# A change to a kernel

A Trainium2 kernel in Tile. Each change is traced through the code before it is run; then its result is given, and at the end why.

## The inputs

From the reference program:

~~~python
D_MODEL = 1024
BATCH = 1
SEQ = 256
DEPTH = 2
CHUNK = 64
EPS = 1e-6
F_MIN = 1e-6
DKA = 128
HA = D_MODEL // DKA
WA = HA * DKA
HB = 8
DKB = D_MODEL // HB
DVB = 2 * DKB
WB_QK = HB * DKB
WB_V = HB * DVB
ROPE_BASE = 10000.0
RET_GN_EPS = 1e-5
NC = 64
HC = D_MODEL // NC
WC = HC * NC
W_LORA = 64
A_LORA = 64
RWKV_GN_EPS = 64e-5
C_SHIFT = 3 * WC + 2 * W_LORA + 2 * A_LORA
IN_SIZES = (WA, WA, WA, WA, WA,
            WB_QK, WB_QK, WB_V, WB_V,
            C_SHIFT, WC,
            3 * D_MODEL)
IN_OFFSETS = tuple(int(v) for v in np.cumsum(IN_SIZES)[:-1])
N_IN = int(sum(IN_SIZES))
kernel_name = "hybrid_hgrn2_retention_rwkv7_bidir"
_first_inputs = setup_inputs
_narrow_inputs = setup_inputs
~~~

The reference program's inputs, by name, type and shape:

~~~text
x: float32 [1, 256, 1024]
norm_g: float32 [2, 1024]
w_in: float32 [2, 1024, 18688]
hgrn_lb_logits: float32 [2, 2, 1024]
hgrn_norm_g: float32 [2, 8, 128]
ret_norm_g: float32 [2, 8, 256]
ret_norm_b: float32 [2, 8, 256]
rwkv_mu: float32 [2, 2, 3328]
rwkv_w0: float32 [2, 2, 1024]
rwkv_w_lora_b: float32 [2, 2, 64, 1024]
rwkv_a0: float32 [2, 2, 1024]
rwkv_a_lora_b: float32 [2, 2, 64, 1024]
rwkv_k_k: float32 [2, 1024]
rwkv_k_a: float32 [2, 1024]
rwkv_r_k: float32 [2, 1024]
rwkv_ln_g: float32 [2, 16, 64]
rwkv_ln_b: float32 [2, 16, 64]
w_branch_a: float32 [2, 1024, 1024]
w_branch_b: float32 [2, 2048, 1024]
w_branch_c: float32 [2, 1024, 1024]
w_out: float32 [2, 1024, 1024]
final_norm_g: float32 [1024]
~~~

## The kernel

This version passes the check below. Parts that the changes do not touch are left out, as marked.

~~~python
import math
from contextlib import ExitStack
import concourse.bass as bass
import concourse.tile as tile
from concourse import mybir
from concourse._compat import with_exitstack
F32 = mybir.dt.float32
F32R = mybir.dt.float32r
U32 = mybir.dt.uint32
AF = mybir.ActivationFunctionType
ALU = mybir.AluOpType
AX = mybir.AxisListType
L = 2
D = 1024
T = 256
# ... lines 16 to 23 stand in the diff
          ("a0", 16), ("kk", 8), ("ka", 8), ("rk", 8), ("lng", 8), ("lnb", 8))
PO = {}
_o = 0
for _n, _c in _PCOLS:
    PO[_n] = _o
# ... lines 29 to 42 stand in the diff
    for p in range(8):
        r.append((("rk", p), "w_in", 0, [(11264 + 128 * p, 128), (11264 + 1024 + 128 * p, 128)]))
        r.append((("vg", p), "w_in", 0, [(11264 + 2048 + 128 * p, 128), (14592 + 128 * p, 128)]))
    for p in range(4):
        for n, o in (("aff", 1024), ("afb", 2048), ("aq", 0), ("ai", 3072), ("ag", 4096)):
            r.append(((n, p), "w_in", 0, [(o + 256 * p, 256)]))
    for p in range(4):
        r.append((("bq", p), "w_in", 0, [(5120 + 256 * p, 256)]))
        r.append((("bk", p), "w_in", 0, [(6144 + 256 * p, 256)]))
# ... lines 52 to 65 stand in the diff
for _i, _b in enumerate(_blocks()):
# ... lines 67 to 73 stand in the diff
    wp = ctx.enter_context(tc.tile_pool(name="wp", bufs=1))
    ps = ctx.enter_context(tc.tile_pool(name="ps", bufs=1, space=bass.MemoryType.PSUM))
# ... lines 76 to 82 stand in the diff
    ident = cc("ident")
    eo = CO["eps"][0]
    EPS = {v: C[:, eo + i:eo + i + 1] for i, v in enumerate((1e-6, 1e-12, 1e-5, 64e-5))}
    P_ = []
    for l in range(L):
# ... lines 88 to 93 stand in the diff
    for l in range(L):
        d = keep.tile([128, 26 + 8 + 8 + 32], F32, name=f"dp{l}")
# ... lines 96 to 106 left out
    mx = keep.tile([128, 16], F32, name="lbmx")
    sm = keep.tile([128, 16], F32, name="lbsm")
# ... lines 109 to 114 left out
    for l in range(L):
        V.tensor_mul(lb[:, l], lb[:, l], sm)
    V.tensor_add(lb[:, 1], lb[:, 0], lb[:, 1])
    V.tensor_sub(lb[:, 1], lb[:, 1], lb[:, 0])
# ... lines 119 to 156 stand in the diff
    def sigmoid_of_exp(t):
        G.tensor_scalar(t, t, EMAX, None, op0=ALU.min)
        S.activation(t, t, AF.Ln, bias=1.0)
        S.activation(t, t, AF.Exp, scale=-1.0)
    def rsqrt(o, i, eps, scale=1.0):
        S.activation(o, i, AF.Ln, bias=EPS[eps], scale=scale)
        S.activation(o, o, AF.Exp, scale=-0.5)
    def silu_from(pool, src, shape, tag, tmp, bufs=1, tb=1):
        g = pool.tile(shape, F32, tag=tag, bufs=bufs, name=tag)
        s = pool.tile(shape, F32, tag=tmp, bufs=tb, name=tmp)
        S.activation(s, src, AF.Exp, scale=-1.0)
        S.copy(g, src)
        sigmoid_of_exp(s)
        G.tensor_mul(g, g, s)
        return g
    def norm_T(l, xs, pool):
        ss = pool.tile([128, 2], F32, tag="n_ss", bufs=1, name="n_ss")
        rs = pool.tile([128, 2], F32, tag="n_rs", bufs=1, name="n_rs")
        xn = pool.tile([128, 2, D], F32, tag="n_xn", bufs=1, name="n_xn")
        for t in range(2):
            S.activation(xn[:, t], xs[:, t], AF.Square, accum_out=ss[:, t:t + 1])
        rsqrt(rs, ss, 1e-6, scale=1.0 / D)
# ... lines 179 to 185 stand in the diff
                    PE.transpose(o[:, j, t * 128:(t + 1) * 128], xn[:, t, k * 128:(k + 1) * 128], ident)
            for j in range(2):
# ... lines 188 to 192 left out
    pers = {}
    def c_setup(pool):
        def zero(name, shape):
# ... lines 196 to 216 stand in the diff
        S.activation(t, src, AF.Copy, scale=DP[l][:, ft:ft + 1])
        V.scalar_tensor_tensor(t[:, 1:T], src[:, 0:T - 1], P_[l][:, mu + ft:mu + ft + 1], t[:, 1:T],
                               op0=ALU.mult, op1=ALU.add)
        V.scalar_tensor_tensor(t[:, 0:T - 1], src[:, 1:T], P_[l][:, mu + 26 + ft:mu + 27 + ft], t[:, 0:T - 1],
                               op0=ALU.mult, op1=ALU.add)
        return t
# ... lines 223 to 226 left out
        S.activation(cw, cw, AF.Exp, scale=-2.0)
# ... lines 228 to 230 left out
    def c_prep(l, p, codes, pool):
        st = {}
        pr = P_[l]
# ... lines 234 to 321 stand in the diff
        s1 = dr.tile([4, 8, 32, 32], F32, tag="s1", name="s1")
        for hb in range(4):
            b = hb % 2
            for d in range(2):
                nc.sync.dma_start(s1[hb, 4 * d:4 * d + 4].rearrange("u j i -> j u i"),
                                  Z[d][32 * hb:32 * hb + 32, :, 5, 32 * b:32 * b + 32])
# ... lines 328 to 411 stand in the diff
        V.tensor_mul(of, o[:, 0], sq)
# ... lines 413 to 419 stand in the diff
        ex = pool.tile([128, 2, 2, T], F32, tag="s_0", bufs=1, name="a_ex")
        for d, n in enumerate(("aff", "afb")):
            o = proj(l, (n, p))
            S.activation(ex[:, :, d], o, AF.Exp, scale=-1.0)
        kqs = pool.tile([128, 2, 3, T], F32, tag="a_kq", bufs=1, name="a_kq")
        lf = pool.tile([128, 2, 2, T], F32, tag="s_1", bufs=1, name="a_lf")
        G.tensor_scalar(ex, ex, EMAX, None, op0=ALU.min)
        S.activation(lf, ex, AF.Ln, bias=1.0)
        kk = kqs[:, :, 0:3:2]
        S.activation(kk, lf, AF.Exp, scale=-1.0)
# ... lines 430 to 441 left out
        sq = pool.tile([128, 2, T], F32, tag="s_tmp", bufs=1, name="s_tmp")
        S.activation(sq, pq, AF.Exp, scale=-1.0)
# ... lines 444 to 453 left out
    def a_head(l, hd, le, kq, v, g, pool, ydst):
        bb = pool.tile([128, 514], F32, tag="a_bb", bufs=1, name="a_bb")
        V.tensor_tensor_scan(bb[:, 0:256], cc("r128"), le[:, 0], 0.0, ALU.mult, ALU.add)
        V.tensor_tensor_scan(bb[:, 511:255:-1], cc("r128"), rev(le[:, 1]), 0.0, ALU.mult, ALU.subtract)
        b2 = bb[:, 0:512].rearrange("p (d t) -> p d t", d=2)
        br = bb.rearrange("p (d t) -> p d t", d=2)
        pt = pool.tile([128, 4, 128], F32, tag="s_p", bufs=1, name="a_pt")
        def halves(ap, s):
            return ap.rearrange("p d (n h s) -> p d n h s", h=2, s=s)
        def pairs(e, s):
# ... lines 464 to 470 stand in the diff
        V.tensor_scalar(ng, b2[:, 1, 128:129], -1.0, None, op0=ALU.mult)
        S.activation(e[:, 0, 128:256], b2[:, 0, 128:256], AF.Exp)
        S.activation(e[:, 1, 0:128], b2[:, 1, 0:128], AF.Exp, scale=-1.0)
        S.activation(e[:, 0, 0:128], b2[:, 0, 0:128], AF.Exp, scale=-1.0, bias=b2[:, 0, 127:128])
        S.activation(e[:, 1, 128:256], b2[:, 1, 128:256], AF.Exp, bias=ng)
        sl = pairs(e, 128)
        o = ps.tile([128, 2, 128], F32, tag="ab", bufs=PB["ab"], name="a_p")
# ... lines 478 to 481 left out
        for s in (64, 32, 16, 8):
            n = 128 // s
            e = pool.tile([128, 2, T], F32, tag="s_e", bufs=2, name="a_e")
            e5, b5 = halves(e, s), halves(b2, s)
# ... lines 486 to 490 left out
            o = ps.tile([128, 2, 128], F32, tag="ab", bufs=PB["ab"], name="a_p")
# ... lines 492 to 502 left out
        S.activation(e2, e, AF.Exp, scale=-1.0)
# ... lines 504 to 506 left out
        ks = pool.tile([128, T], F32, tag="a_ks", bufs=1, name="a_ks")
        G.tensor_add(ks, kq[:, 0], kq[:, 2])
        for m, a, b in (("mlt", e2[:, 0], e[:, 0]), ("mgt", e[:, 1], e2[:, 1]), ("ident", ks, kq[:, 1])):
            o = ps.tile([128, 2, 128], F32, tag="ab", bufs=PB["ab"], name="a_p")
            for t in range(2):
                r = slice(128 * t, 128 * t + 128)
                PE.matmul(o[:, t], a[:, r], b[:, r], start=True, stop=True)
            V.copy_predicated(diag, mask(m), o)
        o = ps.tile([128, 2, T], F32, tag="ab", bufs=PB["ab"], name="a_o")
        p4 = pt.rearrange("p (j i) k -> p j (i k)", j=2)
# ... lines 517 to 523 stand in the diff
        c = PO["hg"] + hd
# ... lines 525 to 535 stand in the diff
            S.copy(qk[:, i], proj(l, (n, p)))
# ... lines 537 to 542 left out
        for h in range(2):
            hd = 2 * p + h
            o = proj(l, ("bv", hd), tok=True)
            v = pool.tile([128, 2, T], F32, tag="s_v", bufs=1, name="b_v")
# ... lines 547 to 553 stand in the diff
                PE.matmul(o[:, t], qk[:, 1, h, 128 * t:128 * t + 128], qk[:, 0, h], start=True, stop=True)
            pm = pool.tile([128, 2, T], F32, tag="s_p", bufs=1, name="b_pm")
            V.tensor_mul(pm, o, gt)
            o = ps.tile([128, 2, T], F32, tag="ab", bufs=PB["ab"], name="b_o")
# ... lines 558 to 561 left out
            rs = pool.tile([128, 2], F32, tag="b_rs", bufs=2, name="b_rs")
# ... lines 563 to 570 left out
            o = ps.tile([128, 2, T], F32, tag="ab", bufs=PB["ab"], name="b_t")
# ... lines 572 to 575 left out
            for j in range(2):
                c = 2 * hd + j
                V.tensor_scalar(y[:, j], o[:, j], P_[l][:, PO["rg"] + c:PO["rg"] + c + 1],
# ... lines 579 to 620 stand in the diff
            V.tensor_add(xs[:, :, r], xs[:, :, r], o)
        return xs
    def final_norm(xs, pool):
        gb = pool.tile([128, D], F32, name="f_g")
        nc.sync.dma_start(gb, fng.to_broadcast([128, D]))
        ss = pool.tile([128, 2], F32, name="f_ss")
        rs = pool.tile([128, 2], F32, name="f_rs")
# ... lines 628 to 634 left out
    x_src = x.rearrange("(t p) d -> p t d", p=128)
    for l in range(layers):
        with tc.tile_pool(name=f"np{l}", bufs=1) as npool:
# ... lines 638 to 665 stand in the diff
                x_src = xd
            elif layers == L:
                final_norm(xs, pool)
            else:
# ... lines 670 to 676 stand in the diff
    put("ident", np.eye(128))
    bones = (i[:, None] // 64 == i[None, :] // 64).astype(np.float64)
    put("bones", bones)
    put("cent", np.eye(128) - bones / 64)
    put("ones", np.ones((128, 128)))
    r, j = (i % 64)[:, None], np.arange(64)[None, :]
    put("masku", np.concatenate([r <= j, j < r, r <= j, r < j], 1))
    put("istack", r == j)
    t = np.arange(256)
    put("r128", np.broadcast_to(t % 128 != 0, (128, 256)))
    put("r64", np.broadcast_to(np.arange(512) % 64 != 0, (128, 512)))
    inv = 10000.0 ** (-np.arange(0, 128, 2, dtype=np.float32) / np.float32(128))
    ang = (t.astype(np.float32)[:, None] * inv.astype(np.float32)[None, :]).astype(np.float64).T
    put("cos", np.concatenate([np.cos(ang), np.cos(ang)], 0))
    put("sin", np.concatenate([-np.sin(ang), np.sin(ang)], 0))
    jj, ii = i[:, None], i[None, :]
    for s in (32, 16, 8):
        put(f"m{s}", (jj // (2 * s) == ii // (2 * s)) & (jj // s != ii // s))
    put("mlt", (jj // 8 == ii // 8) & (jj < ii))
    put("mgt", (jj // 8 == ii // 8) & (jj > ii))
    for n, v in enumerate((1e-6, 1e-12, 1e-5, 64e-5)):
        c[:, CO["eps"][0] + n] = v
    ln = np.log1p(-np.exp2(-5.0 - np.arange(8, dtype=np.float64)))
# ... lines 700 to 719 stand in the diff
    for l in range(L):
        parts = {
            "norm_g": a["norm_g"][l], "lb": a["hgrn_lb_logits"].reshape(-1), "hg": a["hgrn_norm_g"][l].reshape(-1),
# ... lines 723 to 727 left out
        for n, c in _PCOLS:
            pp[l, :, PO[n]:PO[n] + c] = tiles(parts[n])
    lora = np.zeros((L, 8, 128, 4, 128), np.float32)
# ... lines 731 to 738 stand in the diff
    import concourse.bacc as _bacc
    import concourse.tile as _tile
# ... lines 741 to 744 left out
    for name, v in _pack(inputs).items():
        v = _np.ascontiguousarray(v)
# ... lines 747 to 753 stand in the diff
~~~

## The check

Each version is built for the chip and then run in the instruction-level simulator with its race detector on. The run must end, and the outputs must be finite and agree with the reference within bounds. A version can fail by a data race, a semaphore race, a deadlock, NaN or inf, wrong values, a read of memory that it has not written, or a refusal by the build. The simulator fills memory that was never written with NaN and refuses most reads of bytes that still belong to an earlier tile. Tile gives a tile its slot at its first write; tiles of one tag take their slots in the order in which the code first writes them, while other ready work may be reordered; a deadlock over slots is found when the kernel is built.

## Change 1, to the kernel above

~~~diff
--- before.py
+++ after.py
@@ -16,8 +16,14 @@
 NIN = 18688
 KT = D // 128
 NBLK = 93
-WS = (3, 2)
-PB = {"pj": 2, "c": 3, "s": 2, "ab": 1}
+WS = (512, 512)
+TOK = ("ai", "bv", "wo")
+PB = {"pj": 3, "c": 3, "s": 1, "ab": 1}
+LA, ZB, YB, SB = 2, 4, 3, 4
+FILL = {-1: ("A0",), 0: ("A1",), 1: ("A2",), 2: ("A3",), 3: ("B0",), 4: ("B1",), 5: ("B2",), 6: ("B3",)}
+FILL = {k: [(n[0], int(n[1])) for n in v] for k, v in FILL.items()}
+RW = (3, 3, 3)
+TG, YR = 3, 1
 KAPPA = math.exp(-0.5)
 EMAX = 1.8e19
 _PCOLS = (("norm_g", 8), ("lb", 32), ("hg", 8), ("rg", 16), ("rb", 16), ("mu", 52), ("w0", 16),
@@ -29,14 +35,16 @@
     _o += _c
 NP = _o
 _CCOLS = (("ident", 128), ("bones", 128), ("cent", 128), ("ones", 128), ("masku", 256), ("istack", 64),
-          ("r128", 256), ("r64", 512), ("cos", 256), ("sin", 256),
-          ("m32", 128), ("m16", 128), ("m8", 128), ("mlt", 128), ("mgt", 128), ("eps", 8))
+          ("r128", 256), ("r64", 512), ("eps", 8), ("hot", 4))
 CO = {}
 _o = 0
 for _n, _c in _CCOLS:
     CO[_n] = (_o, _o + _c)
     _o += _c
 NCST = _o
+for _i, _n in enumerate(("m32", "m16", "m8", "mlt", "mgt")):
+    CO[_n] = (NCST + 128 * _i, NCST + 128 * _i + 128)
+CO["cos"], CO["sin"] = (NCST + 640, NCST + 896), (NCST + 896, NCST + 1152)
 BK = {}
 def _blocks():
     r = [("codes", "w_in", 0, [(11264 + 3072, 256)])]
@@ -52,14 +60,13 @@
         for h in (2 * p, 2 * p + 1):
             r.append((("bv", h), "w_in", 0, [(7168 + 256 * h, 256)]))
             r.append((("bg", h), "w_in", 0, [(9216 + 256 * h, 256)]))
-    for b in range(4):
-        c = 256 * b
-        for m in range(3):
+    for m in range(3):
+        for b in range(4):
+            c = 256 * b
             r.append((("mg", m, b), "w_in", 0, [(15616 + 1024 * m + c, 256)]))
-        r.append((("wa", b), "w_branch_a", 0, [(c, 256)]))
-        r.append((("wb0", b), "w_branch_b", 0, [(c, 256)]))
-        r.append((("wb1", b), "w_branch_b", 1024, [(c, 256)]))
-        r.append((("wc", b), "w_branch_c", 0, [(c, 256)]))
+            for n, w, r0 in ((("wa", "w_branch_a", 0),), (("wb0", "w_branch_b", 0), ("wb1", "w_branch_b", 1024)),
+                             (("wc", "w_branch_c", 0),))[m]:
+                r.append(((n, b), w, r0, [(c, 256)]))
     for b in range(4):
         r.append((("wo", b), "w_out", 0, [(256 * b, 256)]))
     return r
@@ -67,7 +74,7 @@
     BK[_b[0]] = _i
 assert len(BK) == NBLK
 @with_exitstack
-def trunk(ctx: ExitStack, tc, x, wb, pp, lora, cst, gtab, winit, fng, out, parts="ABCT", layers=L, dbg=None):
+def trunk(ctx: ExitStack, tc, x, wb, pp, lora, cst, gtab, fng, out, parts="ABCT", layers=L, dbg=None):
     nc = tc.nc
     V, S, G, PE = nc.vector, nc.scalar, nc.gpsimd, nc.tensor
     keep = ctx.enter_context(tc.tile_pool(name="keep", bufs=1))
@@ -76,7 +83,7 @@
     dr = ctx.enter_context(tc.tile_pool(name="dr", bufs=2, space=bass.MemoryType.DRAM))
     S.preload_act_table_set("natural_log_exp_and_others")
     C = keep.tile([128, NCST], F32, name="cst")
-    nc.sync.dma_start(C, cst)
+    nc.sync.dma_start(C, cst[:, 0:NCST])
     def cc(n):
         a, b = CO[n]
         return C[:, a:b]
@@ -88,6 +95,10 @@
         t = keep.tile([128, NP], F32, name=f"pp{l}")
         nc.sync.dma_start(t, pp[l])
         P_.append(t)
+    turn = {}
+    def ring(pool, shape, dt, tag, n, name):
+        i = turn[tag] = (turn.get(tag, -1) + 1) % n
+        return pool.tile(shape, dt, tag=f"{tag}{i}", bufs=1, name=name)
     h_hi = keep.tile([128, KT, T], F32R, name="h_hi")
     h_lo = keep.tile([128, KT, T], F32R, name="h_lo")
     DP = []
@@ -119,38 +130,38 @@
     V.tensor_sub(lb[:, 0], lb[:, 0], lb[:, 0])
     V.tensor_scalar(omlb, lb, -1.0, 1.0, op0=ALU.mult, op1=ALU.add)
     def load_w(l, key):
-        his, los = [], []
+        W = []
         for h in range(2):
-            raw = wp.tile([128, 4, 256], F32, tag="wr", bufs=4, name="wr")
+            raw = ring(wp, [128, 1024], F32, "wr", RW[0], "wr")
             nc.sync.dma_start(raw, wb[2 * (l * NBLK + BK[key]) + h])
-            hi = wp.tile([128, 4, 256], F32R, tag="wh", bufs=3, name="wh")
+            hi = ring(wp, [128, 1024], F32R, "wh", RW[1], "wh")
             S.copy(hi, raw)
-            lo = wp.tile([128, 4, 256], F32R, tag="wl", bufs=3, name="wl")
+            lo = ring(wp, [128, 1024], F32R, "wl", RW[2], "wl")
             n = WS[h]
             V.tensor_sub(lo[:, 0:n], raw[:, 0:n], hi[:, 0:n].bitcast(F32))
-            if n < 4:
-                G.tensor_sub(lo[:, n:4], raw[:, n:4], hi[:, n:4].bitcast(F32))
-            his += [hi[:, k] for k in range(4)]
-            los += [lo[:, k] for k in range(4)]
-        return his, los
+            if n < 1024:
+                G.tensor_sub(lo[:, n:], raw[:, n:], hi[:, n:].bitcast(F32))
+            W.append((hi, lo))
+        return W
     def feat_mm(o, W, f, h, first=True, last=True):
-        (whi, wlo), (hhi, hlo) = W, h
+        whi, wlo = (t.rearrange("p (k c) -> p k c", c=128) for t in W[f])
+        hhi, hlo = h
         n = 0
         for k in range(KT):
             for a, b in ((whi, hhi), (whi, hlo), (wlo, hhi)):
-                PE.matmul(o, a[k][:, f * 128:(f + 1) * 128], b[:, k, :],
-                          start=(first and n == 0), stop=(last and n == 3 * KT - 1))
+                PE.matmul(o, a[:, k], b[:, k, :], start=(first and n == 0), stop=(last and n == 3 * KT - 1))
                 n += 1
     def tok_mm(o, W, t, h):
-        (whi, wlo), (hhi, hlo) = W, h
+        hhi, hlo = h
         n = 0
         for k in range(KT):
+            whi, wlo = (w.rearrange("p (k c) -> p k c", c=256)[:, k % 4] for w in W[k // 4])
             for a, b in ((hhi, whi), (hlo, whi), (hhi, wlo)):
-                PE.matmul(o, a[:, k, t * 128:(t + 1) * 128], b[k], start=(n == 0), stop=(n == 3 * KT - 1))
+                PE.matmul(o, a[:, k, t * 128:(t + 1) * 128], b, start=(n == 0), stop=(n == 3 * KT - 1))
                 n += 1
     def proj(l, key, tok=False):
         W = load_w(l, key)
-        o = ps.tile([128, 2, 256], F32, tag="pj", bufs=PB["pj"], name="pj")
+        o = ring(ps, [128, 2, 256], F32, "pj", PB["pj"], f"p_{key if key == 'codes' else key[0]}")
         for f in range(2):
             (tok_mm if tok else feat_mm)(o[:, f], W, f, (h_hi, h_lo))
         return o
@@ -179,7 +190,7 @@
         for t in range(2):
             V.tensor_scalar(xn[:, t], xs[:, t], rs[:, t:t + 1], None, op0=ALU.mult)
         for k2 in range(KT // 2):
-            o = ps.tile([128, 2, 256], F32, tag="pj", bufs=PB["pj"], name="pj")
+            o = ring(ps, [128, 2, 256], F32, "pj", PB["pj"], "pj")
             for j in range(2):
                 k = 2 * k2 + j
                 for t in range(2):
@@ -196,21 +207,16 @@
             t = pool.tile(shape, F32, name=name)
             G.memset(t, 0.0)
             pers[name] = t
-        for n in ("KI", "abd", "bbd", "kbd", "vtbd"):
+        for n in ("abd", "bbd", "kbd", "vtbd"):
             zero(n, [128, 4, 128])
         for n in ("w32", "a21"):
             zero(n, [128, 8, 128])
-        for i in range(3):
-            zero(f"qp{i}", [128, 2, 128])
+        zero("qp", [128, 4, 2, 128])
+        zero("W", [128, 8, 32])
         for i in range(2):
-            zero(f"st{i}", [128, 128])
-        G.tensor_copy(pers["KI"][:, :, 64:128], cc("istack")[:, None, :].to_broadcast([128, 4, 64]))
-    cnt = {"qp": 0, "st": 0}
+            zero(f"mk{i}", [128, 3, 2, 128])
     def rev(ap):
         return ap[:, ::-1]
-    def zpair(zc, n):
-        return bass.AP(
-            tensor=zc.tensor, offset=zc.offset, ap=[list(zc.ap[0]), [64, n], [384, 2], [1, 64]])
     def shift(l, src, ft, pool, tag, bufs=1):
         t = pool.tile([128, T], F32, tag=tag, bufs=bufs, name=tag)
         mu = PO["mu"]
@@ -234,88 +240,80 @@
         def col(n, i):
             return pr[:, PO[n] + i:PO[n] + i + 1]
         o1 = proj(l, ("rk", p))
-        r = shift(l, o1[:, 0], p, pool, "c_r")
-        k = shift(l, o1[:, 1], 8 + p, pool, "c_k")
+        r = shift(l, o1[:, 0], p, pool, "c_r", 2)
+        k = shift(l, o1[:, 1], 8 + p, pool, "c_k", 2)
         o2 = proj(l, ("vg", p))
-        v = shift(l, o2[:, 0], 16 + p, pool, "c_v")
-        st["g"] = silu_from(pool, o2[:, 1], [128, T], "c_g", "c_tmp", bufs=2, tb=3)
-        sq = pool.tile([128, T], F32, tag="c_tmp", bufs=3, name="c_sq")
+        v = shift(l, o2[:, 0], 16 + p, pool, "c_v", LA + 1)
+        st["g"] = silu_from(pool, o2[:, 1], [128, T], "c_g", "c_tmp", bufs=LA + 1, tb=2)
+        sq = pool.tile([128, T], F32, tag="c_tmp", bufs=2, name="c_sq")
         S.activation(sq, k, AF.Square, scale=col("kk", p))
-        pk = ps.tile([128, 2, 256], F32, tag="c", bufs=PB["c"], name="c_pk")
-        PE.matmul(pk[:, 0], cc("bones"), sq, start=True, stop=True)
-        rsqrt(sq, pk[:, 0], 1e-12)
+        pk = ps.tile([128, 256], F32, tag="c", bufs=PB["c"], name="c_pk")
+        PE.matmul(pk, cc("bones"), sq, start=True, stop=True)
+        rsqrt(sq, pk, 1e-12)
         nkk = pool.tile([128, T], F32, tag="c_nkk", bufs=1, name="c_nkk")
         V.scalar_tensor_tensor(nkk, k, DP[l][:, 26 + p:27 + p], sq, op0=ALU.mult, op1=ALU.mult)
-        lt = pool.tile([128, 4, 128], F32, tag="c_lt", bufs=1, name="c_lt")
+        lt = pool.tile([128, 4, 128], F32, tag="c_uu", bufs=1, name="c_lt")
         nc.sync.dma_start(lt, lora[l, p])
-        xw = pool.tile([128, 4, T], F32, tag="c_xw", bufs=1, name="c_xw")
+        xs = pool.tile([128, 2, 520], F32, tag="c_xw", bufs=1, name="c_xw")
+        xw = [xs[:, i, 0:512].rearrange("p (d t) -> p d t", d=2) for i in range(2)]
         for i in range(2):
             o = ps.tile([128, 2, 256], F32, tag="c", bufs=PB["c"], name="c_lo")
             for d in range(2):
                 PE.matmul(o[:, d], lt[:, 2 * i + d], codes[i], start=True, stop=True)
             for d in range(2):
                 c = 42 + 16 * i + 8 * d + p
-                S.activation(xw[:, 2 * i + d], rev(o[:, d]) if d else o[:, d], AF.Exp, scale=-1.0, bias=DP[l][:, c:c + 1])
-        sigmoid_of_exp(xw)
+                S.activation(xw[i][:, d], rev(o[:, d]) if d else o[:, d], AF.Exp, scale=-1.0, bias=DP[l][:, c:c + 1])
+        sigmoid_of_exp(xs[:, :, 0:512])
         ep = pool.tile([128, 2, T], F32, tag="c_ep", bufs=1, name="c_ep")
-        V.tensor_tensor_scan(ep.rearrange("p d t -> p (d t)"), cc("r64"), xw[:, 0:2].rearrange("p d t -> p (d t)"),
+        V.tensor_tensor_scan(ep.rearrange("p d t -> p (d t)"), cc("r64"), xs[:, 0, 0:512],
                              0.0, ALU.mult, ALU.add)
-        em = pool.tile([128, 8, 65], F32, tag="c_em", bufs=1, name="c_em")
+        em = xs[:, 0].rearrange("p (c t) -> p c t", t=65)
         G.memset(em[:, :, 0:1], 1.0)
         S.activation(em[:, :, 1:65], ep.rearrange("p d (c t) -> p (d c) t", t=64), AF.Exp, scale=-KAPPA)
         S.activation(ep, ep, AF.Exp, scale=KAPPA)
-        a = xw[:, 2:4]
+        a = xw[1]
         uu = pool.tile([128, 2, T], F32, tag="c_uu", bufs=1, name="c_uu")
         V.tensor_scalar(uu, a, col("ka", p), DP[l][:, 34 + p:35 + p], op0=ALU.mult, op1=ALU.add)
-        us = pool.tile([128, T], F32, tag="c_tmp", bufs=3, name="c_us")
+        us = pool.tile([128, T], F32, tag="c_bon", bufs=LA + 1, name="c_us")
         V.tensor_add(us, uu[:, 0], rev(uu[:, 1]))
-        rkk = pool.tile([128, T], F32, tag="c_tmp", bufs=3, name="c_rkk")
+        rkk = pool.tile([128, T], F32, tag="c_tmp", bufs=2, name="c_rkk")
         V.scalar_tensor_tensor(rkk, r, col("rk", p), k, op0=ALU.mult, op1=ALU.mult)
         G.tensor_mul(us, us, rkk)
-        PE.matmul(pk[:, 1], cc("bones"), us, start=True, stop=True)
-        bon = pool.tile([128, T], F32, tag="c_bon", bufs=1, name="c_bon")
-        V.tensor_mul(bon, pk[:, 1], v)
-        st["bon"] = bon
-        KI, abd, bbd, kbd, vtbd = (pers[n] for n in ("KI", "abd", "bbd", "kbd", "vtbd"))
+        st["us"] = us
+        abd, bbd, kbd = (pers[n] for n in ("abd", "bbd", "kbd"))
         for d in range(2):
             V.tensor_mul(uu[:, d], uu[:, d], rev(k) if d else k)
-        G.tensor_mul(xw[:, 2:4], a, ep)
-        Z, vb = [], []
+        V.tensor_mul(uu, uu, ep)
+        G.tensor_mul(a, a, ep)
+        Z = []
         for d in range(2):
-            z = pool.tile([128, 4, 9, 64], F32, tag="c_Z", bufs=4, name="c_Z")
+            z = pool.tile([128, 4, 9, 64], F32, tag="c_Z", bufs=ZB, name="c_Z")
             Z.append(z)
             def ch(ap):
                 return (rev(ap) if d else ap).rearrange("p (c t) -> p c t", t=64)
             emd = em[:, 4 * d:4 * d + 4]
-            V.tensor_mul(KI[:, :, 0:64], uu[:, d].rearrange("p (c t) -> p c t", t=64),
-                         ep[:, d].rearrange("p (c t) -> p c t", t=64))
+            kd = uu[:, d].rearrange("p (c t) -> p c t", t=64)
             V.tensor_mul(z[:, :, 4], ch(nkk), emd[:, :, 0:64])
             V.tensor_mul(z[:, :, 1], ch(r), emd[:, :, 1:65])
             G.tensor_mul(z[:, :, 7], cc("istack")[:, None, :].to_broadcast([128, 4, 64]),
                          emd[:, :, 64:65].to_broadcast([128, 4, 64]))
-            aed = xw[:, 2 + d].rearrange("p (c t) -> p c t", t=64)
+            aed = a[:, d].rearrange("p (c t) -> p c t", t=64)
             for h in range(2):
                 q = slice(64 * h, 64 * h + 64)
                 V.scalar_tensor_tensor(bbd[q, :, q], ch(nkk)[q], -1.0, aed[q], op0=ALU.mult, op1=ALU.mult)
-                S.copy(kbd[q, :, q], KI[q, :, 0:64])
+                S.copy(kbd[q, :, q], kd[q])
                 S.copy(abd[q, :, q], z[q, :, 4])
-                S.copy(vtbd[q, :, q], ch(v)[q])
-            o = ps.tile([128, 4, 128], F32, tag="c", bufs=PB["c"], name="c_vt")
-            for c in range(4):
-                PE.transpose(o[:, c], vtbd[:, c], ident)
-            t = pool.tile([128, 4, 128], F32, tag="c_vb", bufs=3, name="c_vb")
-            S.copy(t, o)
-            vb.append(t)
             for c in range(4):
                 o = ps.tile([128, 8, 64], F32, tag="c", bufs=PB["c"], name="c_p1")
                 PE.matmul(o[:, 2:5], bbd[:, c], z[:, c, 1:8:3], start=True, stop=True)
-                PE.matmul(o[:, 1:7:5], abd[:, c], KI[:, c].rearrange("p (b k) -> p b k", k=64), start=True, stop=True)
+                PE.matmul(o[:, 1], abd[:, c], kd[:, c], start=True, stop=True)
+                PE.matmul(o[:, 6], abd[:, c], cc("istack"), start=True, stop=True)
                 PE.matmul(o[:, 0:6:5], kbd[:, c], z[:, c, 1:8:6], start=True, stop=True)
                 V.tensor_mul(z[:, c, 0:6].rearrange("p (a b) k -> p a b k", b=3)[:, :, 0:3:2],
                              o[:, 0:4].rearrange("p (a b) k -> p a b k", b=2),
                              cc("masku").rearrange("p (a b k) -> p a b k", a=2, b=2))
                 S.copy(z[:, c, 4:9:2], o[:, 4:7])
-        st["Z"], st["vb"] = Z, vb
+        st["Z"], st["v"] = Z, v
         return st
     def c_solve(l, p, st, pool):
         Z = st["Z"]
@@ -328,84 +326,121 @@
         M = pool.tile([128, 32, 32], F32, tag="c_M", bufs=1, name="c_M")
         for q in range(4):
             nc.sync.dma_start(M[32 * q:32 * q + 32], s1.rearrange("h u j i -> (h u) j i"))
-        G.memset(M.rearrange("p j i -> p (j i)")[:, 0:1024:33], 1.0)
-        W = pool.tile([128, 8, 32], F32, tag="c_W", bufs=1, name="c_W")
-        nc.sync.dma_start(W, winit.rearrange("p (c i) -> p c i", i=32))
-        for i in range(1, 32):
-            n = i // 4 + 1
-            tp = pool.tile([128, 8, 32], F32, tag="c_tp", bufs=2, name="c_tp")
-            V.tensor_mul(tp[:, 0:n, 0:i + 1], W[:, 0:n, 0:i + 1],
-                         M[:, None, 0:i + 1, i].to_broadcast([128, n, i + 1]))
-            V.tensor_reduce(W[:, 0:n, i], tp[:, 0:n, 0:i + 1], axis=AX.X, op=ALU.add)
+        W = pers["W"]
+        m, w = M.rearrange("p j i -> p (j i)"), W.rearrange("p c i -> p (c i)")
+        G.memset(m[:, 0:1024:33], 1.0)
+        def at(t, o, *dims):
+            return bass.AP(tensor=t.tensor, offset=t.offset + o, ap=[list(t.ap[0])] + [list(x) for x in dims])
+        tp = pool.tile([128, 8, 4, 4], F32, tag="c_tq", bufs=1, name="c_tp")
+        t4 = tp[:, :, 0]
+        V.tensor_mul(t4[:, :, 0:2], at(m, 34, (132, 8), (33, 2)), at(m, 1, (132, 8), (33, 2)))
+        x31, x20 = at(m, 35, (132, 8), (1, 1)), at(m, 2, (132, 8), (1, 2))
+        V.tensor_add(x31, x31, t4[:, :, 1:2])
+        V.tensor_mul(t4[:, :, 2:4], at(m, 35, (132, 8), (32, 2)), at(m, 1, (132, 8), (1, 2)))
+        V.tensor_add(t4[:, :, 1:2], t4[:, :, 2:3], t4[:, :, 3:4])
+        V.tensor_add(x20, x20, t4[:, :, 0:2])
+        V.tensor_mul(tp, at(m, 0, (132, 8), (1, 4), (32, 4)), cc("hot")[:, None, None, :].to_broadcast([128, 8, 4, 4]))
+        V.tensor_reduce(at(w, 0, (36, 8), (1, 4)), tp, axis=AX.X, op=ALU.add)
+        for n in range(1, 8):
+            j = 4 * n
+            tp = pool.tile([128, n, 4, j], F32, tag="c_tq", bufs=1, name="c_tq")
+            sm = pool.tile([128, n, 4], F32, tag="c_ts", bufs=1, name="c_ts")
+            V.tensor_mul(tp, W[:, 0:n, None, 0:j].to_broadcast([128, n, 4, j]),
+                         M[:, 0:j, j:j + 4].rearrange("p j i -> p i j")[:, None].to_broadcast([128, n, 4, j]))
+            V.tensor_reduce(sm, tp, axis=AX.X, op=ALU.add)
+            V.tensor_mul(tp[:, :, :, 0:4], sm[:, :, None, :].to_broadcast([128, n, 4, 4]),
+                         M[:, j:j + 4, j:j + 4].rearrange("p j i -> p i j")[:, None].to_broadcast([128, n, 4, 4]))
+            V.tensor_reduce(W[:, 0:n, j:j + 4], tp[:, :, :, 0:4], axis=AX.X, op=ALU.add)
         s2 = dr.tile([32, 8, 4, 32], F32, tag="s2", name="s2")
         for q in range(4):
             nc.sync.dma_start(s2[:, :, q], W[32 * q:32 * q + 32])
         st["s2"] = s2
     def c_scan(l, p, st, pool, ydst):
-        Z, vb, s2 = st["Z"], st["vb"], st["s2"]
+        Z, v, s2 = st["Z"], st["v"], st["s2"]
         s2v = s2.rearrange("(h u) c q i -> h (c q) u i", h=4)
-        w, a = pers["w32"], pers["a21"]
+        w, a, vtbd, qp = pers["w32"], pers["a21"], pers["vtbd"], pers["qp"]
         for hb in range(4):
             nc.sync.dma_start(w[32 * hb:32 * hb + 32, :, 32 * hb:32 * hb + 32], s2v[hb])
         for h in range(2):
             for d in range(2):
                 G.tensor_scalar(a[64 * h:64 * h + 32, 4 * d:4 * d + 4, 64 * h + 32:64 * h + 64],
                                 Z[d][64 * h:64 * h + 32, :, 5, 32:64], 1.0, None, op0=ALU.mult)
-        oc = [ps.tile([128, 4, 128], F32, tag="s", bufs=PB["s"], name="c_oc") for d in range(2)]
+        half = (slice(0, 64), slice(64, 128))
+        vb = []
+        for d in range(2):
+            vd = (rev(v) if d else v).rearrange("p (c t) -> p c t", t=64)
+            for q in half:
+                S.copy(vtbd[q, :, q], vd[q])
+            o = ps.tile([128, 4, 128], F32, tag="c", bufs=PB["c"], name="c_vt")
+            for c in range(4):
+                PE.transpose(o[:, c], vtbd[:, c], ident)
+            t = pool.tile([128, 4, 128], F32, tag="c_vb", bufs=2, name="c_vb")
+            S.copy(t, o)
+            vb.append(t)
+        def bank(n):
+            return ps.tile([128, 4, 128], F32, tag="c", bufs=PB["c"], name=n)
+        def two(ap):
+            return ap.rearrange("p c (b k) -> p c b k", k=64)
+        rh = [Z[d][:, :, 2:9:6] for d in range(2)]
+        y, t, mt = [], [], []
+        for d in range(2):
+            o = bank("c_o1")
+            for c in range(4):
+                PE.matmul(o[:, c], w[:, 4 * d + c], rh[d][:, c], start=True, stop=True)
+            y.append(pool.tile([128, 4, 128], F32, tag="c_y", bufs=YB, name="c_y"))
+            S.copy(y[d], o)
+        for d in range(2):
+            o = bank("c_o2")
+            for c in range(4):
+                PE.matmul(o[:, c], a[:, 4 * d + c], y[d][:, c], start=True, stop=True)
+            t.append(pool.tile([128, 4, 128], F32, tag="c_y", bufs=YB, name="c_t"))
+            V.tensor_add(two(t[d]), two(o), rh[d])
+        for d in range(2):
+            z, mk = Z[d], pers[f"mk{d}"]
+            o = bank("c_o3")
+            for c in range(4):
+                PE.matmul(o[:, c], w[:, 4 * d + c], t[d][:, c], start=True, stop=True)
+            for q in half:
+                (V.tensor_copy if q.start else S.copy)(qp[q, :, :, q], two(o[q]))
+            ox, oy = bank("c_ox"), bank("c_oy")
+            for c in range(4):
+                PE.matmul(ox[:, c], qp[:, c, 0], z[:, c, 3:5], start=True, stop=True)
+            for c in range(1, 4):
+                PE.matmul(oy[:, c], qp[:, c, 1], z[:, c, 3:5], start=True, stop=True)
+            for q in half:
+                V.tensor_add(mk[q, :, 0, q], ox[q, 0:3, 64:128], z[q, 0:3, 6])
+                V.tensor_add(mk[q, 1:3, 1, q], oy[q, 1:3, 64:128], z[q, 1:3, 7])
+            m = pool.tile([128, 2, 4, 64], F32, tag="c_y", bufs=YB, name="c_mt")
+            V.tensor_add(m[:, 0], ox[:, :, 0:64], z[:, :, 0])
+            V.tensor_add(m[:, 1, 1:4], oy[:, 1:4, 0:64], z[:, 1:4, 1])
+            mt.append(m)
+        oc = [ps.tile([128, 4, 64], F32, tag="s", bufs=PB["s"], name="c_oc") for d in range(2)]
         sb = [None, None]
         for c in range(4):
             for d in range(2):
-                u = 4 * d + c
-                o = ps.tile([128, 512], F32, tag="c", bufs=PB["c"], name="c_p2")
-                rh = Z[d][:, c, 2:9:6]
-                rb = Z[d][:, c, 3:5]
-                PE.matmul(o[:, 0:128], w[:, u], rh, start=True, stop=True)
-                y = pool.tile([128, 128], F32, tag="c_y", bufs=2, name="c_y")
-                S.copy(y, o[:, 0:128])
-                PE.matmul(o[:, 128:256], a[:, u], y, start=True, stop=True)
-                t = pool.tile([128, 128], F32, tag="c_t", bufs=2, name="c_t")
-                V.tensor_add(t.rearrange("p (b k) -> p b k", k=64), o[:, 128:256].rearrange("p (b k) -> p b k", k=64), rh)
-                PE.matmul(o[:, 0:128], w[:, u], t, start=True, stop=True)
-                qp = pers[f"qp{cnt['qp'] % 3}"]
-                cnt["qp"] += 1
-                for h in range(2):
-                    q = slice(64 * h, 64 * h + 64)
-                    i = o[q, 0:128].rearrange("p (a b) -> p a b", a=2)
-                    if h:
-                        S.copy(qp[q, :, q], i)
-                    else:
-                        V.tensor_copy(qp[q, :, q], i)
-                mm = pool.tile([128, 256], F32, tag="c_mm", bufs=2, name="c_mm")
-                PE.matmul(o[:, 256:384], qp[:, 0], rb, start=True, stop=True)
-                n = 1
+                mk = pers[f"mk{d}"]
+                PE.matmul(oc[d][:, c], vb[d][:, c], mt[d][:, 0, c], start=True, stop=(c == 0))
                 if c:
-                    PE.matmul(o[:, 384:512], qp[:, 1], rb, start=True, stop=True)
-                    n = 2
-                V.tensor_add(mm.rearrange("p (a b k) -> p a b k", a=2, b=2)[:, 0:n],
-                             o[:, 256:512].rearrange("p (a b k) -> p a b k", a=2, b=2)[:, 0:n], zpair(Z[d][:, c], n))
-                PE.matmul(oc[d][:, c], vb[d][:, c], mm[:, 0:128], start=True, stop=(c == 0))
+                    PE.matmul(oc[d][:, c], sb[d], mt[d][:, 1, c], start=False, stop=True)
+                if c == 3:
+                    continue
+                o = ps.tile([128, 128], F32, tag="c", bufs=PB["c"], name="c_st")
+                PE.matmul(o, mk[:, c, 0], vb[d][:, c], start=True, stop=(c == 0))
                 if c:
-                    PE.matmul(oc[d][:, c], sb[d], mm[:, 128:256], start=False, stop=True)
-                if c < 3:
-                    s_ = pers[f"st{cnt['st'] % 2}"]
-                    cnt["st"] += 1
-                    for h in range(2):
-                        q = slice(64 * h, 64 * h + 64)
-                        if h:
-                            S.copy(s_[q, q], oc[d][q, c, 64:128])
-                        else:
-                            V.tensor_copy(s_[q, q], oc[d][q, c, 64:128])
-                    o2 = ps.tile([128, 128], F32, tag="c", bufs=PB["c"], name="c_st")
-                    PE.transpose(o2, s_, ident)
-                    sb[d] = pool.tile([128, 128], F32, tag="c_sb", bufs=2, name="c_sb")
-                    S.copy(sb[d], o2)
+                    PE.matmul(o, mk[:, c, 1], sb[d], start=False, stop=True)
+                sb[d] = pool.tile([128, 128], F32, tag="c_sb", bufs=SB, name="c_sb")
+                (S.copy if d else V.tensor_copy)(sb[d], o)
+        bon = st["us"]
+        o = ps.tile([128, 256], F32, tag="c", bufs=PB["c"], name="c_pb")
+        PE.matmul(o, cc("bones"), bon, start=True, stop=True)
+        V.tensor_mul(bon, o, v)
         osum = pool.tile([128, 4, 64], F32, tag="c_os", bufs=1, name="c_os")
         S.copy(osum, oc[0][:, :, 0:64])
         V.tensor_add(osum, osum, oc[1][:, ::-1, 63::-1])
         of = osum.rearrange("p c t -> p (c t)")
         o = ps.tile([128, 2, 256], F32, tag="c", bufs=PB["c"], name="c_gn")
         PE.matmul(o[:, 0], cc("cent"), of, start=True, stop=True)
-        sq = pool.tile([128, T], F32, tag="c_tmp", bufs=3, name="c_sq2")
+        sq = pool.tile([128, T], F32, tag="c_tmp", bufs=2, name="c_sq2")
         S.activation(sq, o[:, 0], AF.Square)
         PE.matmul(o[:, 1], cc("bones"), sq, start=True, stop=True)
         rsqrt(sq, o[:, 1], 64e-5, scale=1.0 / 64)
@@ -413,7 +448,7 @@
         pr = P_[l]
         G.tensor_scalar(of, of, pr[:, PO["lng"] + p:PO["lng"] + p + 1], pr[:, PO["lnb"] + p:PO["lnb"] + p + 1],
                         op0=ALU.mult, op1=ALU.add)
-        G.tensor_add(of, of, st["bon"])
+        G.tensor_add(of, of, bon)
         G.tensor_mul(of, of, st["g"])
         nc.sync.dma_start(ydst[:, p], of)
     def a_pair(l, p, pool, ydst):
@@ -464,7 +499,7 @@
             sl = pool.tile([128, 2, T], F32, tag="a_sl", bufs=2, name="a_sl")
             e5, k5, s5 = halves(e, s), halves(kq, s), halves(sl, s)
             G.tensor_mul(s5[:, :, :, 0], k5[:, 0:2, :, 0], e5[:, :, :, 0])
-            G.tensor_mul(s5[:, ::-1, :, 1], k5[:, 1:3, :, 1], e5[:, :, :, 1])
+            V.tensor_mul(s5[:, ::-1, :, 1], k5[:, 1:3, :, 1], e5[:, :, :, 1])
             return sl
         e = pool.tile([128, 2, T], F32, tag="s_e", bufs=2, name="a_e")
         ng = pool.tile([128, 1], F32, tag="a_ng", bufs=2, name="a_ng")
@@ -517,7 +552,7 @@
         for t in range(2):
             PE.matmul(o[:, 0], v[:, t], p4[:, t], start=(t == 0), stop=(t == 1))
         y = pool.tile([128, T], F32, tag="a_y", bufs=1, name="a_y")
-        rs = pool.tile([128, T], F32, tag="a_rs", bufs=1, name="a_rs")
+        rs = pool.tile([128, T], F32, tag="a_ks", bufs=1, name="a_rs")
         S.activation(rs, o[:, 0], AF.Square)
         PE.matmul(o[:, 1], cc("ones"), rs, start=True, stop=True)
         rsqrt(rs, o[:, 1], 1e-6, scale=1.0 / 128)
@@ -525,11 +560,18 @@
         V.scalar_tensor_tensor(y, o[:, 0], P_[l][:, c:c + 1], rs, op0=ALU.mult, op1=ALU.mult)
         G.tensor_mul(y, y, g)
         nc.sync.dma_start(ydst[:, hd], y)
+    only = {}
+    def for_a(pool):
+        only["A"] = t = pool.tile([128, 640], F32, tag="ab_c", bufs=1, name="a_c")
+        nc.sync.dma_start(t, cst[:, NCST:NCST + 640])
+    def for_b(pool):
+        only["B"] = t = pool.tile([128, 2, T], F32, tag="ab_c", bufs=1, name="b_c")
+        nc.sync.dma_start(t, cst[:, NCST + 640:NCST + 1152].rearrange("p (a t) -> p a t", a=2))
     def mask(n):
-        return cc(n).bitcast(U32)[:, None, :].to_broadcast([128, 2, 128])
+        a, b = CO[n]
+        return (C[:, a:b] if a < NCST else only["A"][:, a - NCST:b - NCST]).bitcast(U32)[:, None, :].to_broadcast([128, 2, 128])
     def b_pair(l, p, pool, ydst):
-        c4 = cc("cos")[:, None, :].to_broadcast([128, 4, T])
-        s4 = cc("sin")[:, None, :].to_broadcast([128, 4, T])
+        c4, s4 = (only["B"][:, i:i + 1].to_broadcast([128, 4, T]) for i in range(2))
         qk = pool.tile([128, 2, 2, T], F32, tag="s_0", bufs=1, name="b_z")
         sw = pool.tile([128, 2, 2, T], F32, tag="s_1", bufs=1, name="b_sw")
         for i, n in enumerate(("bq", "bk")):
@@ -547,7 +589,7 @@
             S.copy(v, o)
             o = proj(l, ("bg", hd))
             g = silu_from(pool, o, [128, 2, T], "s_g", "s_tmp")
-            gt = pool.tile([128, 2, T], F32, tag="s_q", bufs=1, name="b_gt")
+            gt = pool.tile([128, 2, T], F32, tag="a_sl", bufs=2, name="b_gt")
             nc.sync.dma_start(gt, gtab[hd].rearrange("p (j i) -> p j i", j=2))
             o = ps.tile([128, 2, T], F32, tag="ab", bufs=PB["ab"], name="b_s")
             for t in range(2):
@@ -579,42 +621,47 @@
                                 P_[l][:, PO["rb"] + c:PO["rb"] + c + 1], op0=ALU.mult, op1=ALU.add)
             G.tensor_mul(y, y, g)
             nc.sync.dma_start(ydst[:, 2 * hd:2 * hd + 2], y)
-    def load_y(src, pool, n):
-        raw = pool.tile([128, KT, T], F32, tag="yr", bufs=1, name="yr")
-        nc.sync.dma_start(raw, src)
+    def load_y(src, early, pool, n):
         hi = pool.tile([128, KT, T], F32R, name=f"yh{n}")
-        S.copy(hi, raw)
         lo = pool.tile([128, KT, T], F32R, name=f"yl{n}")
-        V.tensor_sub(lo, raw, hi.bitcast(F32))
+        for k in range(0, KT, 4):
+            raw = early.tile([128, 4, T], F32, tag="yr", bufs=YR, name="yr")
+            nc.sync.dma_start(raw, src[:, k:k + 4])
+            S.copy(hi[:, k:k + 4], raw)
+            V.tensor_sub(lo[:, k:k + 4], raw, hi[:, k:k + 4].bitcast(F32))
         return hi, lo
-    def tail(l, ya, yb, yc, x_src, pool):
-        Y = [load_y(ya, pool, 0), load_y(yb[:, 0:8], pool, 1), load_y(yb[:, 8:16], pool, 2), load_y(yc, pool, 3)]
-        xs = pool.tile([128, 2, D], F32, name="t_xs")
-        nc.sync.dma_start(xs, x_src)
-        m_hi = pool.tile([128, KT, T], F32R, name="m_hi")
-        m_lo = pool.tile([128, KT, T], F32R, name="m_lo")
-        for b in range(4):
-            acc = pool.tile([128, 2, T], F32, tag="t_acc", bufs=2, name="t_acc")
-            for m in range(3):
+    def tail(l, ya, yb, yc, x_src, early, pool):
+        acc = [early.tile([128, 2, T], F32, name=f"t_acc{b}") for b in range(4)]
+        Y, xs = [], None
+        for m in range(3):
+            br = ((("wa", 0),), (("wb0", 1), ("wb1", 2)), (("wc", 3),))[m]
+            for b in range(4):
                 o = proj(l, ("mg", m, b))
-                g = pool.tile([128, 2, T], F32, tag="t_g", bufs=2, name="t_g")
+                g = early.tile([128, 2, T], F32, tag="t_g", bufs=TG, name="t_g")
                 S.activation(g, o, AF.Exp, scale=-1.0)
                 sigmoid_of_exp(g)
+                if b == 0:
+                    Y += [load_y(src, early, pool if m else early, n) for src, n in (((ya, 0),), ((yb[:, 0:8], 1), (yb[:, 8:16], 2)), ((yc, 3),))[m]]
                 o = [ps.tile([128, 256], F32, tag="c", bufs=PB["c"], name="t_o") for f in range(2)]
-                br = ((("wa", b), 0),) if m == 0 else ((("wb0", b), 1), (("wb1", b), 2)) if m == 1 else ((("wc", b), 3),)
                 for i, (key, y) in enumerate(br):
-                    W = load_w(l, key)
+                    W = load_w(l, (key, b))
                     for f in range(2):
                         feat_mm(o[f], W, f, Y[y], first=(i == 0), last=(i == len(br) - 1))
                 for f in range(2):
-                    V.tensor_mul((g if m else acc)[:, f], o[f], g[:, f])
+                    V.tensor_mul((g if m else acc[b])[:, f], o[f], g[:, f])
                 if m:
-                    G.tensor_add(acc, acc, g)
-            S.copy(m_hi[:, 2 * b:2 * b + 2], acc)
-            V.tensor_sub(m_lo[:, 2 * b:2 * b + 2], acc, m_hi[:, 2 * b:2 * b + 2].bitcast(F32))
+                    G.tensor_add(acc[b], acc[b], g)
+                if m == 2:
+                    if b == 0:
+                        xs = pool.tile([128, 2, D], F32, name="t_xs")
+                        nc.sync.dma_start(xs, x_src)
+                        m_hi = pool.tile([128, KT, T], F32R, name="m_hi")
+                        m_lo = pool.tile([128, KT, T], F32R, name="m_lo")
+                    S.copy(m_hi[:, 2 * b:2 * b + 2], acc[b])
+                    V.tensor_sub(m_lo[:, 2 * b:2 * b + 2], acc[b], m_hi[:, 2 * b:2 * b + 2].bitcast(F32))
         for b in range(4):
             W = load_w(l, ("wo", b))
-            o = ps.tile([128, 2, 256], F32, tag="pj", bufs=PB["pj"], name="pj")
+            o = ring(ps, [128, 2, 256], F32, "pj", PB["pj"], "pj")
             for t in range(2):
                 tok_mm(o[:, t], W, t, (m_hi, m_lo))
             r = slice(256 * b, 256 * b + 256)
@@ -638,28 +685,34 @@
             xs = npool.tile([128, 2, D], F32, name="xs")
             nc.sync.dma_start(xs, x_src)
             norm_T(l, xs, npool)
-        with tc.tile_pool(name=f"mx{l}", bufs=1) as pool:
+        with tc.tile_pool(name=f"mx{l}", bufs=1) as pool, tc.tile_pool(name=f"ab{l}", bufs=1, side="right") as abp:
             ya, yb, yc = (dbg.get("y" + n) if dbg else dr.tile([128, w, T], F32, tag="y" + n, name="y" + n)
                           for n, w in (("a", 8), ("b", 16), ("c", 8)))
             if "C" in parts:
                 c_setup(pool)
                 codes = c_codes(l, pool)
             st = {}
-            for p in range(-2, 8):
+            for p in range(-LA, 8):
                 if "C" in parts:
                     if p >= 0:
                         c_scan(l, p, st.pop(p), pool, yc)
-                    if p + 2 < 8:
-                        st[p + 2] = c_prep(l, p + 2, codes, pool)
-                        c_solve(l, p + 2, st[p + 2], pool)
-                if "A" in parts and 0 <= p < 4:
-                    a_pair(l, p, pool, ya)
-                if "B" in parts and p >= 4:
-                    b_pair(l, p - 4, pool, yb)
+                    if p + LA < 8:
+                        st[p + LA] = c_prep(l, p + LA, codes, pool)
+                        c_solve(l, p + LA, st[p + LA], pool)
+                for n, i in FILL.get(p, ()):
+                    if n in parts:
+                        if n == "A":
+                            if i == 0:
+                                for_a(abp)
+                            a_pair(l, i, abp, ya)
+                        else:
+                            if i == 0:
+                                for_b(abp)
+                            b_pair(l, i, abp, yb)
         if "T" not in parts:
             continue
-        with tc.tile_pool(name=f"tl{l}", bufs=1) as pool:
-            xs = tail(l, ya, yb, yc, x_src, pool)
+        with tc.tile_pool(name=f"te{l}", bufs=1, side="right", reuse_waits="tile") as early, tc.tile_pool(name=f"tl{l}", bufs=1, reuse_waits="tile") as pool:
+            xs = tail(l, ya, yb, yc, x_src, early, pool)
             if l + 1 < layers:
                 xd = dr.tile([128, 2, D], F32, tag="xd", name="xd")
                 nc.sync.dma_start(xd, xs)
@@ -670,7 +723,7 @@
                 nc.sync.dma_start(out.rearrange("(t p) d -> p t d", p=128), xs)
 def _consts():
     import numpy as np
-    c = np.zeros((128, NCST), np.float32)
+    c = np.zeros((128, NCST + 1152), np.float32)
     def put(n, a):
         c[:, CO[n][0]:CO[n][1]] = a
     i = np.arange(128)
@@ -700,20 +753,20 @@
     dist = np.abs(np.arange(256)[:, None] - t[None, :])
     g = np.exp(dist[None] * ln[:, None, None]) * 128.0 ** -0.5
     g = g.reshape(8, 2, 128, 256).transpose(0, 2, 1, 3).reshape(8, 128, 512).astype(np.float32)
-    ci = np.arange(256)[None, :]
-    winit = ((ci % 32) == 4 * (ci // 32) + (i // 32)[:, None]).astype(np.float32)
-    return c, np.ascontiguousarray(g), winit
+    put("hot", (i // 32)[:, None] == np.arange(4)[None, :])
+    return c, np.ascontiguousarray(g)
 def _pack(inputs):
     import numpy as np
     a = {k: np.asarray(v) for k, v in inputs.items()}
-    wb = np.empty((L * NBLK, 2, 128, 4, 256), np.float32)
+    wb = np.empty((L * NBLK, 2, 128, 1024), np.float32)
     for l in range(L):
         for n, (key, mat, r0, cols) in enumerate(_blocks()):
-            o = 0
-            for c0, w in cols:
-                m = a[mat][l, r0:r0 + 1024, c0:c0 + w].reshape(2, 4, 128, w)
-                wb[l * NBLK + n, :, :, :, o:o + w] = m.transpose(0, 2, 1, 3)
-                o += w
+            m = np.concatenate([a[mat][l, r0:r0 + 1024, c0:c0 + w] for c0, w in cols], 1)
+            if key[0] in TOK:
+                m = m.reshape(2, 4, 128, 256).transpose(0, 2, 1, 3)
+            else:
+                m = m.reshape(8, 128, 2, 128).transpose(2, 1, 0, 3)
+            wb[l * NBLK + n] = m.reshape(2, 128, 1024)
     def tiles(v):
         return v.reshape(-1, 128).T
     pp = np.empty((L, 128, NP), np.float32)
@@ -731,8 +784,8 @@
     for i, n in enumerate(("rwkv_w_lora_b", "rwkv_a_lora_b")):
         for d in range(2):
             lora[:, :, 64 * d:64 * d + 64, 2 * i + d] = a[n][:, d].reshape(L, 64, 8, 128).transpose(0, 2, 1, 3)
-    c, g, wi = _consts()
-    return {"x": a["x"].reshape(T, D), "wb": wb.reshape(-1, 128, 4, 256), "pp": pp, "lora": lora, "cst": c, "gtab": g, "winit": wi,
+    c, g = _consts()
+    return {"x": a["x"].reshape(T, D), "wb": wb.reshape(-1, 128, 1024), "pp": pp, "lora": lora, "cst": c, "gtab": g,
             "fng": a["final_norm_g"].reshape(1, D)}
 def kernel(**inputs):
     import numpy as _np
@@ -747,7 +800,7 @@
         arrays[f"in_{name}_dram"] = v
         args.append(nc.dram_tensor(f"in_{name}_dram", v.shape, _mybir.dt.from_np(v.dtype), kind="ExternalInput").ap())
     args.append(nc.dram_tensor("out_0_dram", (T, D), _mybir.dt.float32, kind="ExternalOutput").ap())
-    with _tile.TileContext(nc) as tc:
+    with _tile.TileContext(nc, schedule_with_timeline_sim=True) as tc:
         trunk(tc, *args)
     r = _run(nc, [arrays], core_ids=[0])
     return r.results[0]["out_0_dram"].reshape(1, T, D)
~~~

### Trace

1. The hunks, in order.
- Constants: `PB` 3/3/1/1, `LA, ZB, YB, SB = 2, 4, 3, 4`, `FILL`, `TOK`.
- `_CCOLS`: masks, cos and sin move past `NCST` = 1612; `hot` added. Tail blocks reordered.
- `ring`: fixed rotation over tags with `bufs=1` for `wr`, `wh`, `wl`, `pj`; new weight views.
- `c_setup`: persistent `qp`, `W`, `mk0/1`.
- `c_prep`: `em` aliases `xs[:, 0]`, `lt` shares `c_uu`, `kd` replaces `KI`.
- `c_solve`: inversion by 4×4 blocks.
- `c_scan`: batched phases; two `oc` tiles on one `s` slot; state by matmul.
- A/B: one multiply moves to VectorE; `a_ks`, `a_sl`, `ab_c` shared.
- Tail: loop over m outside; pool `early`; new pools in the driver.
- `_consts`, `_pack`: layouts.

2. PSUM banks. Each tile is at most 2048 bytes per partition: 3 `pj` + 3 `c` + 1 `s` + 1 `ab` = 8 banks, the count in the Trainium skill, "PSUM — Partial Sum Buffer". The GpSimd work (`lo`, `em` memset, `a`) touches SBUF only.

3. Weights. Feature blocks pack as `[f, p, k, c]`; `feat_mm` views `W[f]` as `p k c`, c=128, k=0..7. Token blocks pack as `[half, p, k4, 256]`; `tok_mm` takes `W[k // 4]` at `k % 4`; k=5 gives half 1, row block 1, rows 640..767. `"codes"[0]` is `"c"`, not in `TOK`. The call for `ai` is left out. `lo` is covered by columns 0:512 and 512:1024. For m=1, `wb0` takes ring slots a, b and `wb1` takes c, a; slot a is freed by `feat_mm(o[0], ...)` of `wb0`, which needs nothing later.

4. `c_prep`. 520 = 8×65. The scan reads `xs[:, 0, 0:512]` into `ep` before the memset and the Exp overwrite it on the same tracked tile; `em` is then written in full. `lt` is last read by the `c_lo` matmuls, before `uu` is first written. `us` is formed before `uu` is scaled; `uu*k*ep` equals the old `KI[:, :, 0:64]`, and `o[:, 6]` uses `istack` directly. `c_tmp` with 2 slots: `s`, `sq`, `rkk`, each dead before the second next. `c_v`, `c_g`, `c_bon`: preps 0 and 1, scan 0, prep 2, so 3 slots suffice. The body of `c_codes` is partly left out.

5. `c_solve` arithmetic. The old loop gives W = (I−N)⁻¹, N strictly upper from the mask `r < j`. Index is 32j+i, block stride 132. `t4[0:2]` = (m34·m1, m67·m34) = (N12N01, N23N12). m35 += N12N23 gives D13. `t4[2:4]` = (m35·m1, m67·m2) = (D13·N01, N23·N02). Then m2 += N01N12 and m3 += the sum: D02, D03 correct. With the diagonal set to 1, `hot` picks row q and the reduce writes `w[36b + i]` = `W[b, 4b+i]`. Trip n=1: `sm` = W[0, 0:4]·M[0:4, 4:8], times D of block 1, into `W[:, 0:1, 4:8]`. Trip n=7: rows 0..6, columns 28:32, highest read m index 1023. Columns below 4c of row c keep the zero of `zero("W", ...)`; the others are rewritten before being read at every p. The result matches.

6. `c_scan` values. `zpair` stepped `[64, n], [384, 2]`: z0, z6 for a=0 and z1, z7 for a=1. The new adds pair `ox` with z0 and z6, `oy` with z1 and z7. The old state was the transpose of blockdiag(vbᵀM), that is M_hᵀ·vb_h; `PE.matmul(o, mk[:, c, 0], vb[d][:, c])` with block-diagonal `mk` gives that. Unwritten parts: `oy[:, 0]` and `m[:, 1, 0]` are never read (`1:4`, `if c`); `mk[:, c, 1]` is read for c=1, 2, which `1:3` writes.

7. Does `PB["s"] = 1` deadlock, with `oc[0]` and `oc[1]` interleaved in the code? `oc[1]` waits until `S.copy(osum, oc[0]...)`. So `oc[0]` must finish without it. It needs sb(0,0), sb(1,0), sb(2,0). The `c_sb` write order is (0,0), (0,1), (1,0), (1,1), (2,0), (2,1). The `c_st` matmuls for d=1 read `mk1`, `vb[1]`, `sb[1]`, never `oc[1]`. Tiles (0,1) and (1,1) stay held for the deferred `oc[1]` matmuls; (0,0) is freed after `oc[0][:, 1]` and c_st(1,0), and (2,0), the fifth tile, takes it. `oc[0][:, 3]` runs, the copy frees the bank, `oc[1]` proceeds. With `SB = 4` and reordering of ready work there is no cycle.

8. `c_y` with 3 slots: y0, y1, t0; t1 after y0 is consumed by `c_o2`; mt0 after y1; mt1 after t0. `c`: o3, ox, oy fill three slots and o3 is freed by the `qp` copies. `qp` is rewritten for d=1 after the d=0 matmuls read it, a tracked dependency.

9. Written-bits in `oc[d]`. A `start=True` matmul clears the bits of the whole bank on the quadrants it writes, by the Trainium skill, "PSUM — Partial Sum Buffer". In code order each chunk's start and accumulate are adjacent. Could chunk c+1's start go ahead of chunk c's accumulate? Tile keeps TensorE writes to one bank of a tile in queue order, and that page states matmuls complete in program order. The pair stays intact.

10. A/B sharing. `ks` is last read by the `ident` matmuls before `rs` is written. `gt` has the shape and `bufs=2` of `a_sl`. `for_a` precedes A0 at p=−1; `for_b` at p=3 follows A3 at p=2, so one `ab_c` slot does. `mask("m32")` reads columns 0:128 of `only["A"]`; `ident` stays in `C`. cos and sin are the two halves of 640:1152.

11. Tail. `Y` fills as index 0, then 1 and 2, then 3, each at b=0 before use. `acc[b]` is written at m=0, added to at m=1, 2, split at m=2. `yr` with one slot runs load, copy, subtract in turn. The printed tiles take about 34 + 76 KiB over about 61 KiB, well inside.

12. SBUF in the mix phase, near the ≈208 KiB limit. Printed tiles of `mx`: before 101408 bytes, now 27648 + 16384 + 2048 + 4160 + 2048 + 36864 + 4096 + 3136 + 128 + 4096 + 6144 + 2048 + 1024 = 109824, up 8416. `C` falls 11088 → 6448 (−4640), `wp` 40960 → 36864 (−4096), `ab_c` +2560, `a_rs` −1024, `s_q` −2048 if no omitted line uses it. Net −832, or +1216 otherwise. The absolute total cannot be formed because A/B tiles are left out.

13. Weighing. No certain fault appears in the printed lines. The riskiest new access is the first write of `oc[1]` on the single `s` slot; it is closed by `bufs=SB` = 4 on `c_sb`, which lets `oc[0]` reach its copy. Residual risks are SBUF space within about a KiB of the former total and the new pool options. The version is expected to pass.

Verdict before the run: it passes the check (chance of passing: 68 in 100).

### Result

The version passed the check.

## Why change 1 passed

A near version deadlocked:

~~~text
DeadlockException: Deadlock detected!
Tile b_c_5029 (needed by I-5030, InstDMACopy from kernel.py::569) is waiting for a slot of tag 'ab_c' of pool 'ab0' (bufs=1); all of that tag's slots are held by a_c_923.
Tile c_oc_1558 (needed by I-1564, InstMatmult from kernel.py::422) is waiting for a slot of tag 's' of pool 'ps' (bufs=1); all of that tag's slots are held by c_oc_1557.
Tile c_sb_1588 (needed by I-1589, InstTensorCopy from kernel.py::432) is waiting for a slot of tag 'c_sb' (without tag= or offset=, a tile's tag is its name) of pool 'mx0' (bufs=2); all of that tag's slots are held by c_sb_1567, c_sb_1581.
[cut]
~~~

From that version to this one:

~~~diff
--- before.py
+++ after.py
@@ -20,5 +20,5 @@
 TOK = ("ai", "bv", "wo")
 PB = {"pj": 3, "c": 3, "s": 1, "ab": 1}
-LA, ZB, YB, SB = 2, 4, 3, 2
+LA, ZB, YB, SB = 2, 4, 3, 4
 FILL = {-1: ("A0",), 0: ("A1",), 1: ("A2",), 2: ("A3",), 3: ("B0",), 4: ("B1",), 5: ("B2",), 6: ("B3",)}
 FILL = {k: [(n[0], int(n[1])) for n in v] for k, v in FILL.items()}
@@ -245,6 +245,6 @@
         o2 = proj(l, ("vg", p))
         v = shift(l, o2[:, 0], 16 + p, pool, "c_v", LA + 1)
-        st["g"] = silu_from(pool, o2[:, 1], [128, T], "c_g", "c_tmp", bufs=LA + 1, tb=3)
-        sq = pool.tile([128, T], F32, tag="c_tmp", bufs=3, name="c_sq")
+        st["g"] = silu_from(pool, o2[:, 1], [128, T], "c_g", "c_tmp", bufs=LA + 1, tb=2)
+        sq = pool.tile([128, T], F32, tag="c_tmp", bufs=2, name="c_sq")
         S.activation(sq, k, AF.Square, scale=col("kk", p))
         pk = ps.tile([128, 256], F32, tag="c", bufs=PB["c"], name="c_pk")
@@ -277,5 +277,5 @@
         us = pool.tile([128, T], F32, tag="c_bon", bufs=LA + 1, name="c_us")
         V.tensor_add(us, uu[:, 0], rev(uu[:, 1]))
-        rkk = pool.tile([128, T], F32, tag="c_tmp", bufs=3, name="c_rkk")
+        rkk = pool.tile([128, T], F32, tag="c_tmp", bufs=2, name="c_rkk")
         V.scalar_tensor_tensor(rkk, r, col("rk", p), k, op0=ALU.mult, op1=ALU.mult)
         G.tensor_mul(us, us, rkk)
@@ -441,5 +441,5 @@
         o = ps.tile([128, 2, 256], F32, tag="c", bufs=PB["c"], name="c_gn")
         PE.matmul(o[:, 0], cc("cent"), of, start=True, stop=True)
-        sq = pool.tile([128, T], F32, tag="c_tmp", bufs=3, name="c_sq2")
+        sq = pool.tile([128, T], F32, tag="c_tmp", bufs=2, name="c_sq2")
         S.activation(sq, o[:, 0], AF.Square)
         PE.matmul(o[:, 1], cc("bones"), sq, start=True, stop=True)
~~~

The weak place is `oc = [ps.tile(..., tag="s", bufs=PB["s"], ...) for d in range(2)]`. The earlier kernel gave the tag two slots; now it has one. `oc[1]` cannot be written until `S.copy(osum, oc[0][:, :, 0:64])` frees the slot, so `oc[0]` must finish alone.

The deciding rule is that of the check: a tile gets its slot at its first write, and tiles of one tag are first written in code order. The counts come from the code. The `c_sb` order is (c, d) = (0,0), (0,1), (1,0), (1,1), (2,0), (2,1). Tiles (0,1) and (1,1) are read by `PE.matmul(oc[d][:, c], sb[d], ...)` at d=1, so both stay held. The last chunk of `oc[0]` needs (2,0).

With `SB = 2` those two fill the tag. The message shows it: `c_sb_1588`, needed by a tensor copy (the `V.tensor_copy` branch, d=0), waits on `c_sb_1567` and `c_sb_1581`, while `c_oc_1558` waits on `c_oc_1557`. Counting tiles and instructions in code order from `c_oc_1557` puts the first `oc[1]` matmul at 1564 and the `c_sb` tiles at 1562, 1567, 1574, 1581 and 1588, so these are (2,0), (0,1) and (1,1). The `ab_c` wait is likely downstream of the cycle. The build gave no program.

`SB = 4` leaves two slots beside the held pair, so (2,0) is written, `oc[0]` completes, and `oc[1]` follows. By the same count 3 would do (not run). The diff also cuts `c_tmp` from 3 slots to 2, which returns the 1024 bytes per partition that the two added `c_sb` slots take; that tag is not part of the cycle.

On a chip. No chip run of this version is shown, and a pass in the simulator leaves that open.

The trace in hindsight. Step 7 decided it: it named the single `s` slot, the two held `c_sb` tiles and `SB = 4`.

Step 12 is false in "`C` falls 11088 → 6448 (−4640)": the old `C` had 2760 columns, 11040 bytes, a fall of 4592. Its "Net −832, or +1216" becomes −784, or +1264.

Step 9 rested on assumed builder ordering of the `oc` matmuls; the simulator follows the written-bits, so the pass settles it for this schedule in the simulator alone. Steps 3, 4, 10 and 12 rested partly on left-out lines: the `ai` call, `c_codes`, the mask uses, the A/B tiles. The result settles the doubts on SBUF space and the new pool options.

To carry over. When a tag is cut to fewer slots than the tiles that the code writes interleaved, list every tile that the deferred instructions still read, and check that each such tag has a slot beyond those held so that the first tile can reach its last reader.
